# A change to a kernel

A Trainium2 kernel in raw Bass. Each change is traced through the code before it is run; then its result is given, and at the end why.

## The inputs

From the reference program:

~~~python
D_MODEL = 1024
BATCH = 1
SEQ = 256
DEPTH = 2
N_META = 16
D_FF = 2816
NORM_EPS = 1e-6
RET_HEADS = 4
RET_DK = 128
RET_DV = 128
RET_CHUNK = 128
GDN_HEADS = 4
GDN_DK = 128
GDN_DV = 128
GDN_CONV = 4
GDN_CHUNK = 64
GDN_QKV = 2 * GDN_HEADS * GDN_DK + GDN_HEADS * GDN_DV
SWA_HEADS = 8
SWA_KV_HEADS = 2
SWA_DH = 64
SWA_WINDOW = 128
SB_HEADS = 8
SB_DH = 64
ATT_BLOCK = 128
AB_WIDTHS = (RET_HEADS * RET_DK, RET_HEADS * RET_DK, RET_HEADS * RET_DV, RET_HEADS * RET_DV,
             GDN_QKV, GDN_HEADS * GDN_DV, GDN_HEADS, GDN_HEADS)
AB_IN = 2 * RET_HEADS * RET_DK + 2 * RET_HEADS * RET_DV + GDN_QKV + GDN_HEADS * GDN_DV + 2 * GDN_HEADS
AB_OUT = RET_HEADS * RET_DV + GDN_HEADS * GDN_DV
CD_WIDTHS = (SWA_HEADS * SWA_DH, SWA_KV_HEADS * SWA_DH, SWA_KV_HEADS * SWA_DH,
             SB_HEADS * SB_DH, SB_HEADS * SB_DH, SB_HEADS * SB_DH)
CD_IN = SWA_HEADS * SWA_DH + 2 * SWA_KV_HEADS * SWA_DH + 3 * SB_HEADS * SB_DH
_drawn_inputs = setup_inputs
def setup_inputs(seed: int = 0) -> dict:
    key = jax.random.key(seed)
    ks = jax.random.split(key, 16)
    f32 = jnp.float32
    n_even = (DEPTH + 1) // 2
    n_odd = DEPTH // 2
    def dense(k, shape, fan_in):
        return jax.random.normal(k, shape, f32) * fan_in ** -0.5
    x = jax.random.normal(ks[0], (BATCH, SEQ, D_MODEL), f32)
    meta_tokens = jax.random.normal(ks[1], (N_META, D_MODEL), f32)
    norm_gains = 1.0 + 0.01 * jax.random.normal(ks[2], (DEPTH, 6, D_MODEL), f32)
    ffn_w_gate = dense(ks[3], (DEPTH, 2, D_MODEL, D_FF), D_MODEL)
    ffn_w_up = dense(ks[4], (DEPTH, 2, D_MODEL, D_FF), D_MODEL)
    ffn_w_down = dense(ks[5], (DEPTH, 2, D_FF, D_MODEL), D_FF)
    ab_w_in = dense(ks[6], (n_even, D_MODEL, AB_IN), D_MODEL)
    ab_conv_w = dense(ks[7], (n_even, GDN_CONV, GDN_QKV), GDN_CONV)
    ab_a_log = jnp.log(jax.random.uniform(ks[8], (n_even, GDN_HEADS), f32, 1.0, 16.0))
    dt = jnp.exp(jax.random.uniform(ks[9], (n_even, GDN_HEADS), f32, math.log(1e-3), math.log(1e-1)))
    ab_dt_bias = dt + jnp.log(-jnp.expm1(-dt))
    ab_out_norm = 1.0 + 0.01 * jax.random.normal(ks[10], (n_even, GDN_DV), f32)
    ab_w_out = dense(ks[11], (n_even, AB_OUT, D_MODEL), AB_OUT)
    cd_w_in = dense(ks[12], (n_odd, D_MODEL, CD_IN), D_MODEL)
    cd_sinks = jax.random.normal(ks[13], (n_odd, SWA_HEADS), f32)
    cd_w_out = dense(ks[14], (n_odd, CD_OUT, D_MODEL), CD_OUT)
    return {"x": x, "meta_tokens": meta_tokens, "norm_gains": norm_gains,
            "ffn_w_gate": ffn_w_gate, "ffn_w_up": ffn_w_up, "ffn_w_down": ffn_w_down,
            "ab_w_in": ab_w_in, "ab_conv_w": ab_conv_w, "ab_a_log": ab_a_log, "ab_dt_bias": ab_dt_bias,
            "ab_out_norm": ab_out_norm, "ab_w_out": ab_w_out,
            "cd_w_in": cd_w_in, "cd_sinks": cd_sinks, "cd_w_out": cd_w_out}
def setup_inputs(seed=0):
    import zlib
    import numpy as np
    out = dict(_drawn_inputs(seed))
    spreads = {}
    factors = {'ab_out_norm': 8.0, 'cd_sinks': 8.0}
    for name, (base, spread) in spreads.items():
        noise = np.random.default_rng([zlib.crc32(name.encode()), seed]).standard_normal(out[name].shape)
        drawn = base * np.exp(spread * noise) if base else spread * noise
        out[name] = __import__('jax').numpy.asarray(drawn.astype(out[name].dtype))
    for name, factor in factors.items():
        out[name] = (out[name] * factor).astype(out[name].dtype)
    return out
~~~

## The kernel

This version passes the check below. Parts that the changes do not touch are left out, as marked.

~~~python
from contextlib import ExitStack
import concourse.bass as bass
from concourse import mybir
import numpy as np
F32 = mybir.dt.float32
F32R = mybir.dt.float32r
ALU = mybir.AluOpType
ACT = mybir.ActivationFunctionType
AX = mybir.AxisListType
P = 128
N_META = 16
SEQ = 256
T = N_META + SEQ
D = 1024
KD = D // P
FF = 2816
KF = FF // P
EPS = 1e-6
CB = 256
KH = KF // 2
RAW = KH * CB
NRAW = 4
NW = 2
NPAIR = FF // CB
NBLK = D // CB
BANK = 512
LN_HALF = float(np.log(0.5))
LN_QSCALE = float(-0.5 * np.log(128.0))
EXP_SET = "natural_log_exp_and_others"
SILU_SET = "silu_and_others"
AB_IN = 4104
CD_IN = 2304
AB_CHUNKS = AB_IN // CB
CD_CHUNKS = CD_IN // CB
# ... lines 35 to 38 left out
TP = 2 * P + TAIL
# ... lines 40 to 44 left out
HS, DH = 8, 64
# ... lines 46 to 49 left out
HS, DH = 8, 64
# ... lines 51 to 54 left out
HS, DH = 8, 64
# ... lines 56 to 90 left out
class Steps:
    def __init__(self, engine, sem):
        self.engine, self.sem, self.n, self.loop = engine, sem, 0, 0
    def done(self, ins):
        ins.then_inc(self.sem, 1)
        self.n += 1
        self.engine.wait_ge(self.sem, self.n + self.loop)
    def enter(self, i, steps):
        self.loop, self.until = i * steps, self.n + steps
    def leave(self, steps, count):
        assert self.n == self.until
        self.n += steps * (count - 1)
        self.loop = 0
def build(nc, a, c, out):
# ... lines 105 to 108 left out
    def sb(name, free, dtype=F32, parts=P):
        size = 4
        for n in free:
            size *= n
        t = at(name, [parts, *free], dtype, place[0])
        place[0] += size + (-size) % 64
        return t
    def sem(name):
        return ctx.enter_context(nc.semaphore(name))
    with ctx:
        raw = sb("raw", [NRAW, RAW])
        w_hi = sb("w_hi", [NW, RAW], F32R)
        w_lo = sb("w_lo", [NW, RAW], F32R)
        hT = sb("hT", [KD, T])
        yT = sb("yT", [KD, T])
        u_hi = sb("u_hi", [KD, T], F32R)
        u_lo = sb("u_lo", [KD, T], F32R)
        ss = sb("ss", [T])
        lnv = sb("lnv", [T])
        rstd = sb("rstd", [2, T])
        ident = sb("ident", [P])
        ones = sb("ones", [P])
        gains = sb("gains", [12 * KD])
# ... lines 132 to 134 left out
        convw = sb("convw", [4 * 12])
        w_ba = sb("w_ba", [KD, 2 * HG])
        dt4 = sb("dt4", [HG])
        alog4 = sb("alog4", [HG])
        out_norm = sb("out_norm", [1])
        scratch = place[0]
# ... lines 141 to 147 stand in the diff
        x_tok = at("x_tok", [P, 3, D], F32, arena)
        g_tok = at("g_tok", [12 * KD, P], F32, arena + 3 * D * 4)
        o_tok = at("o_tok", [P, 2, D], F32, arena)
        cw_tok = at("cw_tok", [4 * 12, P], F32, arena + 3 * D * 4 + P * 4)
# ... lines 152 to 196 left out
        sbq = sb("sbq", [HS // 2, T])
        sbk = sb("sbk", [HS // 2, T])
        sbv = sb("sbv", [HS // 2, T])
        cq = sb("cq", [HS // 2, TP])
        kdup = sb("kdup", [2, T])
        cv = sb("cv", [T])
        window = sb("window", [3, T])
        before = sb("before", [SBW])
# ... lines 205 to 216 left out
        ps = ctx.enter_context(nc.psum_tensor("ps", [P, 8, BANK], F32))
# ... lines 218 to 220 left out
        s_gT = sem("gains_transposed")
        s_gains = sem("gains_ready")
        s_xT = sem("input_transposed")
        s_raw = [sem(f"raw_loaded_{i}") for i in range(NRAW)]
        s_hi = sem("hi_split")
        s_lo = sem("lo_split")
# ... lines 227 to 238 stand in the diff
        s_ulo = sem("u_lo_ready")
        s_act = sem("act_step")
        s_dve = sem("dve_step")
# ... lines 242 to 244 left out
        s_cwT = sem("conv_weights_transposed")
        s_cwc = sem("conv_weights_copied")
# ... lines 247 to 309 left out
        s_cdc = sem("cd_chunk_copied")
# ... lines 311 to 349 left out
        subs, n, f = [], 0, 0
        for kind, layer in SUBLAYERS:
# ... lines 352 to 355 left out
        def rows(n):
            for kind, b, _, _ in subs:
                if b <= n < b + SIZES[kind]:
                    return KH if kind == "ffn" and n - b >= 2 * NPAIR else KD
        def gain(layer, s, m):
            g = (layer * 6 + s) * KD + m
# ... lines 362 to 367 stand in the diff
            return 4 - 4 * (j % 2)
        XB = 2
        @block.sync
        def _(sp):
            sp.dma_start(ident[:, :], c["c_ident"]).then_inc(s_const, 16)
            sp.dma_start(x_tok[:, 0, :], a["x"][0, 0:P, :]).then_inc(s_in, 16)
            sp.dma_start(x_tok[:, 1, :], a["x"][0, P:2 * P, :]).then_inc(s_in, 16)
            sp.dma_start(x_tok[0:N_META, 2, :], a["meta_tokens"]).then_inc(s_in, 16)
            sp.dma_start(cw_tok[:, :], a["ab_conv_w"][0].rearrange("k (m p) -> (k m) p", p=P)).then_inc(s_in, 16)
            sp.dma_start(g_tok[:, :], a["norm_gains"].rearrange("l s (m p) -> (l s m) p", p=P)).then_inc(s_in, 16)
# ... lines 378 to 381 left out
            for k, (kind, b, layer, f) in enumerate(subs):
# ... lines 383 to 405 left out
                if kind == "ab":
                    w_in = a["ab_w_in"][0].rearrange("(k p) c -> p k c", p=P)
                    w_out = a["ab_w_out"][0].rearrange("(k p) c -> p k c", p=P)
                    for n, c0 in enumerate(AB_ORDER):
                        load(b + n, w_in[:, :, c0:c0 + CB])
                        if n == 4:
                            sp.wait_ge(s_used, NW + b + 1)
                            sp.dma_start(rope[:, :, :], c["c_rope"]).then_inc(s_tab, 16)
                            sp.dma_start(decay[:, :, :], c["c_decay"]).then_inc(s_tab, 16)
                    for blk in range(NBLK):
                        load(b + AB_CHUNKS + blk, w_out[:, :, blk * CB:(blk + 1) * CB])
                if kind == "cd":
                    w_in = a["cd_w_in"][0].rearrange("(k p) c -> p k c", p=P)
                    w_out = a["cd_w_out"][0].rearrange("(k p) c -> p k c", p=P)
                    for n in range(CD_CHUNKS):
# ... lines 421 to 426 stand in the diff
                            for h in range(4):
                                sp.dma_start(sinks2[h * TAIL:(h + 1) * TAIL, :],
                                             a["cd_sinks"][:, 2 * h:2 * h + 2].to_broadcast([TAIL, 2])).then_inc(s_cdtab, 16)
                    for blk in range(NBLK):
                        load(b + CD_CHUNKS + blk, w_out[:, :, blk * CB:(blk + 1) * CB])
            for t in range(2):
                sp.wait_ge(s_oc, 2 * t + 2)
                sp.dma_start(out[0, t * P:(t + 1) * P, :], o_tok[:, t, :]).then_inc(s_out, 16)
# ... lines 435 to 442 stand in the diff
                        pool.memset(t[:, :, T:TP], 0.0).then_inc(s_pads, 1)
# ... lines 444 to 449 stand in the diff
            step = Steps(act, s_act)
            def hi(n, i=0):
                if n >= n_chunks:
                    return
                act.wait_ge(s_raw[n % NRAW], 16 * (n // NRAW + 1) + i * 16)
# ... lines 455 to 489 stand in the diff
                act.activation(u_hi[:, m, :], yT[:, m, :], ACT.Copy).then_inc(s_mhi, 1)
            def out_projection(k, b):
                for blk in range(NBLK):
                    hi(b + blk + 2) if blk < 3 else None
                    y_block(k, blk, b + blk)
            def ab(k, b):
                act.preload_act_table_set(SILU_SET)
                for st in range(AB_CHUNKS + 2):
# ... lines 498 to 500 left out
                    if n in AB_GATES:
                        act.wait_ge(s_used, NW + b + n + 1)
                        to, m = (rg, n - 6) if n < 8 else (gz, n - 8)
# ... lines 504 to 516 left out
                    if n in AB_CONV:
                        act.wait_ge(s_conv, n + 1)
                        to, m = (gq, gk, gv)[n // 2], 2 * (n % 2)
                        act.activation(to[:, m:m + 2, 0:T], cacc[:, n % 2, :, :], ACT.Silu).then_inc(s_csilu, 1)
                    v = st - 12
                    if 0 <= v < 4:
# ... lines 523 to 526 left out
                        act.activation(l2r[:, :, :], l2r[:, :, :], ACT.Exp, scale=-0.5,
                                       bias=LN_QSCALE if v < 2 else 0.0).then_inc(s_l2r, 1)
# ... lines 529 to 560 left out
                for r in range(3):
                    for g, (lo_, hi_) in enumerate(GROUPS):
                        act.wait_ge(s_round, 3 * r + g + 1)
                        for z in range(2):
                            src = blocks(4 * g + z, lo_, hi_) if g < 2 else ps[:, 0, z * P:(z + 1) * P]
                            ins = act.activation(PP[:, z, lo_:hi_, :], src, ACT.Copy)
                        ins.then_inc(s_P, 1)
                for m in range(3):
                    for g, (lo_, hi_) in enumerate(GROUPS[:2]):
                        act.wait_ge(s_w1, 2 * m + g + 1)
                        act.activation(w1[:, lo_:hi_, :], blocks(4 * g, lo_, hi_), ACT.Copy).then_inc(s_w1c, 1)
                for t, (lo_, hi_) in enumerate(GROUPS):
                    act.wait_ge(s_vn, t + 1)
                    act.activation(vnew[:, 0:hi_ - lo_, :], blocks(1, lo_, hi_), ACT.Copy).then_inc(s_vnc, 1)
                    act.wait_ge(s_o, t + 1)
                    act.activation(O[:, lo_:hi_, :], blocks(2, lo_, hi_), ACT.Copy).then_inc(s_oc2, 1)
                act.wait_ge(s_oc2, 3)
                act.activation(PP[:, 0, :, :], O, ACT.Square).then_inc(s_osq, 1)
                act.wait_ge(s_oss, 1)
                step.done(act.activation(r9[:, :], r9[:, :], ACT.Ln, bias=EPS, scale=1.0 / P))
                act.activation(r9[:, :], r9[:, :], ACT.Exp, scale=-0.5).then_inc(s_ort, 1)
# ... lines 582 to 606 stand in the diff
                for t in range(3):
                    act.activation(sbv_tok[:, t, :], ps[:, 5 + t, :], ACT.Copy).then_inc(s_vTc, 1)
                def stick_scores(x):
# ... lines 610 to 612 left out
                    act.activation(zs[:, :, :], ps[:, 0:4, 0:SBW], ACT.Copy, scale=DH ** -0.5).then_inc(s_zc, 1)
# ... lines 614 to 616 left out
                    act.activation(sp1[:, :, :], sp1[:, :, :], ACT.Ln, bias=1.0).then_inc(s_sp, 1)
# ... lines 618 to 623 left out
                for u in range(UNITS):
                    n, keys = unit_shape(u)
                    act.wait_ge(s_wm, u + 1)
                    for m in range(n):
                        act.activation(unit_probs(u)[:, m, :], unit_probs(u)[:, m, :], ACT.Exp,
                                       bias=wmx[:, u % 2, 0, m:m + 1], accum_out=wmx[:, u % 2, 2, m:m + 1])
# ... lines 630 to 642 left out
                    src = ps[:, 6 + u % 2, :]
# ... lines 644 to 651 left out
                act.activation(u_hi[:, 0:4, :], yT[:, 0:4, :], ACT.Copy).then_inc(s_mhi, 1)
# ... lines 653 to 656 left out
                act.wait_ge(s_soc, 2)
                act.activation(u_hi[:, 4:8, :], yT[:, 4:8, :], ACT.Copy).then_inc(s_mhi, 1)
# ... lines 659 to 685 stand in the diff
                else:
                    cd(k, b)
                post_norm(k, kind)
        @block.vector
        def _(dve):
# ... lines 691 to 696 stand in the diff
                dve.wait_ge(s_hi, n + 1 + i * 4)
# ... lines 698 to 715 stand in the diff
                    dve.tensor_tensor(ss[:, :], y_sq[:, q % 2, 0, :], y_sq[:, q % 2, 1, :], ALU.add).then_inc(s_ss, 1)
# ... lines 717 to 722 stand in the diff
                for m in range(KD + 1):
                    if m < KD:
                        dve.scalar_tensor_tensor(yT[:, m, :], hT[:, m, :], gain(layer, norm_of(k), m), rstd[:, 1, :],
                                                 ALU.mult, ALU.mult).then_inc(s_u32, 1)
                    if m:
# ... lines 728 to 743 stand in the diff
                dve.tensor_tensor(u_lo[:, m, :], yT[:, m, :], u_hi[:, m, :].bitcast(F32), ALU.subtract).then_inc(s_mlo, 1)
            def out_projection(k, b):
                for blk in range(NBLK):
                    lo(b + blk + 2) if blk < 3 else None
                    add_squares(k, blk)
            def conv(n):
                for m in range(2):
                    src, tile_ = ps[:, 2 * (n % 2) + m, :], 2 * n + m
# ... lines 752 to 762 left out
            def ab(k, b):
                for st in range(AB_CHUNKS + 2):
# ... lines 765 to 780 left out
                    if n in AB_ROT:
# ... lines 782 to 784 left out
                        to, m = (rq, rk)[(n - 10) // 2], 2 * (n % 2)
# ... lines 786 to 878 left out
                for r in range(1, 4):
                    for g, (lo_, hi_) in enumerate(GROUPS):
                        dve.wait_ge(s_round, 3 * r + g + 1)
                        for z in range(2):
                            src = blocks(4 * g + 2 + z, lo_, hi_) if g < 2 else ps[:, 2, z * P:(z + 1) * P].unsqueeze(1)
# ... lines 884 to 916 left out
                dve.tensor_reduce(r9[:, :], PP[:, 0, :, :], AX.X, ALU.add).then_inc(s_oss, 1)
                dve.wait_ge(s_ort, 1)
                dve.tensor_tensor(O, O, over(r9[:, :], [P, 9, P]), ALU.mult).then_inc(s_on, 1)
                dve.wait_ge(s_ot, 1)
                for t, (c0, n) in enumerate(TOK):
                    src = blocks(4 + t, 0, 4) if t < 2 else \
                        ps[:, 6, 0:P].rearrange("p (h t) -> p h t", t=TAIL)[:, :, 0:n]
                    ins = dve.scalar_tensor_tensor(yT[:, 4:8, c0:c0 + n], src, out_norm[:, :], gz[:, :, c0:c0 + n],
                                                   ALU.mult, ALU.mult)
                ins.then_inc(s_m32, 1)
# ... lines 927 to 934 stand in the diff
                for u in range(UNITS):
                    n, keys = unit_shape(u)
                    t = (0, 1, 1, 2)[u]
                    sink = (sinks8[:, 0, :], sinks8[:, 1, 0:4], sinks8[:, 1, 4:8], sinks2[:, :])[u]
                    neg_max, sink_exp, total, sink_arg = (wmx[:, u % 2, z, 0:n] for z in range(4))
                    dve.wait_ge(s_ws, u + 1)
                    if u >= 2:
                        dve.wait_ge(s_wt, u - 1)
                    for m0, src in unit_scores(u):
                        w = src.shape[1]
                        ins = dve.scalar_tensor_tensor(unit_probs(u)[:, m0:m0 + w, :], src, DH ** -0.5,
                                                       window[:, t:t + 1, 0:keys].to_broadcast([P, w, keys]),
                                                       ALU.mult, ALU.add)
                    step.done(ins)
                    step.done(dve.tensor_reduce(neg_max, unit_probs(u), AX.X, ALU.max))
                    step.done(dve.tensor_tensor(neg_max, neg_max, sink, ALU.max))
                    step.done(dve.tensor_tensor(sink_arg, sink, neg_max, ALU.subtract))
                    dve.tensor_scalar(neg_max, neg_max, -1.0, None, ALU.mult).then_inc(s_wm, 1)
                    dve.wait_ge(s_we, u + 1)
                    step.done(dve.tensor_tensor(total, total, sink_exp, ALU.add))
                    step.done(dve.reciprocal(total, total))
                    dve.tensor_tensor(unit_probs(u), unit_probs(u), over(total, [P, n, keys]), ALU.mult).then_inc(s_wp, 1)
                split_lo(2)
                for x in range(2):
                    dve.wait_ge(s_zc, x + 1)
                    step.done(dve.tensor_scalar(lb[:, :, :], zs[:, :, :], 0.0, None, ALU.min))
                    dve.wait_ge(s_sp, x + 1)
                    step.done(dve.tensor_tensor(lb[:, :, :], lb[:, :, :], sp1[:, :, :], ALU.subtract))
                    step.done(dve.tensor_tensor(lm[:, :, :], lb[:, :, :], zs[:, :, :], ALU.subtract))
                    valid = before[:, :].unsqueeze(1).to_broadcast([P, 4, SBW])
                    dve.tensor_tensor(lm[:, :, :], lm[:, :, :], valid, ALU.mult).then_inc(s_lm, 1)
                    dve.wait_ge(s_cum, x + 1)
                    dve.tensor_tensor(zs[:, :, :], lb[:, :, :], ps[:, 4:8, 0:SBW], ALU.add).then_inc(s_aw, 1)
                    dve.wait_ge(s_ae, x + 1)
# ... lines 969 to 1010 stand in the diff
                    dve.tensor_copy(o_tok[:, t, g * BANK:(g + 1) * BANK], ps[:, 2 + 2 * t + g, :]).then_inc(s_oc, 1)
# ... lines 1012 to 1018 stand in the diff
                        if ready and m == 0:
                            ready(kk)
                        w = slice(kk * CB + m * P, kk * CB + m * P + P)
                        wh, wl = w_hi[:, n % NW, w], w_lo[:, n % NW, w]
                        o = ps[:, bank + m, 0:T]
# ... lines 1024 to 1042 stand in the diff
            def out_projection(b, half0):
                for blk in range(NBLK):
# ... lines 1045 to 1062 stand in the diff
                                o = ps[h * TAIL:h * TAIL + w, 7, 8 * t:8 * t + 8]
# ... lines 1064 to 1069 stand in the diff
                            pe.wait_ge(s_rot, n - 11)
                        for m in range(2):
                            ins = mm(ps[:, 4 + m, 0:T], swap[:, :], qraw[:, m, :])
# ... lines 1073 to 1215 left out
                    ins.then_inc(s_o, 1)
                pe.wait_ge(s_on, 1)
                for q in range(9):
# ... lines 1219 to 1229 stand in the diff
                for t, (k0, _) in enumerate(SB_TILES):
                    for m in range(4):
                        ins = pe.transpose(ps[:, 5 + t, m * P:(m + 1) * P], sbv[:, m, k0:k0 + P], ident[:, :])
                ins.then_inc(s_vT, 1)
                pe.wait_ge(s_cdpad, 1)
                def half(s):
                    return slice(s * DH, (s + 1) * DH)
                def window_scores(u):
                    if u:
                        pe.wait_ge(s_wm, u)
                    for h in range(HS):
                        s_, t_ = h % 2, h // 2
                        q, kk = cq[half(s_), t_, :], kdup[half(s_), h // 4, :]
# ... lines 1243 to 1250 left out
                for u in range(UNITS):
# ... lines 1252 to 1256 left out
                    for m in range(n):
                        src = unit_probs(u)[:, m, :]
# ... lines 1259 to 1270 left out
                    for h in range(HS):
                        s_, t_, g_ = h % 2, h // 2, slice(h // 4 * DH, h // 4 * DH + DH)
# ... lines 1273 to 1295 left out
                for x in range(2):
# ... lines 1297 to 1309 left out
                    for h in range(4 * x, 4 * x + 4):
                        for j, (k0, q0) in enumerate(SB_TILES):
                            ins = mm(ps[half(h % 2), 4 + h // 2 % 2, q0:T], sbv_tok[:, j, h * DH:(h + 1) * DH],
                                     zs[:, h % 4, offs[j]:offs[j] + T - q0], j == 0, j == 2)
                    ins.then_inc(s_so, 1)
# ... lines 1315 to 1336 stand in the diff
                    pair(b, f, NPAIR - 2)
                    pair(b, f, NPAIR - 1)
                    for blk in range(NBLK):
                        for half in range(2):
# ... lines 1341 to 1351 stand in the diff
                    pe.wait_ge(s_h, KD // 2 * len(subs) + 2 * g + 2)
                    for m in range(4):
                        src = hT[:, 4 * g + m, N_META + t * P:N_META + (t + 1) * P]
                        ins = pe.transpose(ps[:, 2 + 2 * t + g, m * P:(m + 1) * P], src, ident[:, :])
# ... lines 1356 to 1369 left out
~~~

## The check

Each version is built for the chip and then run in the instruction-level simulator with its race detector on. The run must end, and the outputs must be finite and agree with the reference within bounds. A version can fail by a data race, a semaphore race, a deadlock, NaN or inf, wrong values, a read of memory that it has not written, or a refusal by the build. The simulator fills memory that was never written with NaN and refuses most reads of bytes that still belong to an earlier tile.

## Change 1, to the kernel above

~~~diff
--- before.py
+++ after.py
@@ -141,7 +141,7 @@
         gates = sb("gates", [2, 2, T])
         prod = sb("prod", [2, 2, T])
         y_sq = sb("y_sq", [2, 2, T])
-        h_sq = sb("h_sq", [2, 2, T])
+        h_sq = sb("h_sq", [KD // 2, 2, T])
         arena = place[0]
         hid_hi = at("hid_hi", [P, KF, T], F32R, arena)
         hid_lo = at("hid_lo", [P, KF, T], F32R, arena + KF * T * 4)
@@ -227,12 +227,19 @@
         s_used = sem("chunk_used")
         s_silu = sem("silu_ready")
         s_hid = sem("hidden_ready")
+        s_prod = sem("hidden_product_ready")
+        s_hhi = sem("hidden_hi_ready")
+        s_gs = sem("gate_scaled")
+        s_ytile = sem("last_output_tile_but_one")
+        s_ysq0 = sem("first_tile_squared")
         s_ysq = sem("y_squared")
         s_ss = sem("y_squares_added")
         s_ysum = sem("y_sum_ready")
         s_h = sem("h_group_ready")
         s_hsq = sem("h_squared")
+        s_hadd = sem("h_squares_added")
         s_hsum = sem("h_squares_summed")
+        s_pool = sem("pool_step")
         s_rstd = sem("rstd_ready")
         s_u32 = sem("u32_ready")
         s_uhi = sem("u_hi_ready")
@@ -362,6 +369,10 @@
             return gains[:, g:g + 1]
         def norm_of(k):
             return 2 * (k % 3)
+        def sum_bank(kind):
+            return 7 if kind == "cd" else 1
+        def rstd_two(slot):
+            return rstd[:, slot:slot + 1, :].to_broadcast([P, 2, T])
         def two(b):
             return ps[:, b:b + 2, 0:T]
         def pair_banks(j):
@@ -421,6 +432,7 @@
                         load(b + n, w_in[:, :, n * CB:(n + 1) * CB])
                         if n == 4:
                             sp.wait_ge(s_used, NW + b + 1)
+                            sp.wait_ge(s_hsum, k + 1)
                             sp.dma_start(window[:, :, :], c["c_window"]).then_inc(s_cdtab, 16)
                             sp.dma_start(before[:, :], c["c_before"]).then_inc(s_cdtab, 16)
                             sp.dma_start(sinks8[:, 1, :], a["cd_sinks"].to_broadcast([P, HS])).then_inc(s_cdtab, 16)
@@ -435,8 +447,14 @@
             sp.wait_ge(s_out, 32)
         @block.gpsimd
         def _(pool):
+            step = Steps(pool, s_pool)
             pool.memset(ones[:, :], 1.0).then_inc(s_ones, 1)
-            for kind, b, _, _ in subs:
+            for k, (kind, b, _, _) in enumerate(subs):
+                if kind != "ab":
+                    for g in range(1, KD // 2):
+                        pool.wait_ge(s_hsq, KD // 2 * k + g + 1)
+                        step.done(pool.tensor_tensor(h_sq[:, 0, :, :], h_sq[:, 0, :, :], h_sq[:, g, :, :], ALU.add))
+                    pool.tensor_tensor(h_sq[:, 0, 0, :], h_sq[:, 0, 0, :], h_sq[:, 0, 1, :], ALU.add).then_inc(s_hadd, 1)
                 if kind == "ab":
                     pool.wait_ge(s_used, NW + b + 1)
                     for t in (gq, gk, gv):
@@ -444,6 +462,7 @@
                     pool.memset(ba[:, :, :], 0.0).then_inc(s_pads, 1)
                 if kind == "cd":
                     pool.wait_ge(s_used, NW + b + 1)
+                    pool.wait_ge(s_hsum, k + 1)
                     pool.memset(cq[:, :, T:TP], 0.0).then_inc(s_cdpad, 1)
         @block.scalar
         def _(act):
@@ -455,35 +474,51 @@
                 act.wait_ge(s_used, n + 1 + i * 4)
                 act.activation(w_hi[:, n % NW, 0:rows(n) * CB], raw[:, n % NRAW, 0:rows(n) * CB], ACT.Copy)\
                     .then_inc(s_hi, 1)
-            def silu(b, f, j, i=0):
-                act.wait_ge(s_used, NW + b + 2 * j + 1 + i * 4)
-                act.wait_ge(s_hid, NPAIR * f + j + 1 + i * 2)
-                act.activation(gates[:, j % 2, :, :], two(pair_banks(j)), ACT.Silu).then_inc(s_silu, 1)
+            def silu(f, j, i=0):
+                act.wait_ge(s_gs, NPAIR * f + j + 1 + i * 2)
+                act.activation(gates[:, j % 2, :, :], gates[:, j % 2, :, :], ACT.Silu).then_inc(s_silu, 1)
+            def hidden_hi(f, j, i=0):
+                act.wait_ge(s_prod, 2 + NPAIR * f + j + 1 + i * 2)
+                act.activation(hid_hi[:, bass.ds(i * 4 + 2 * j, 2), :], prod[:, j % 2, :, :], ACT.Copy).then_inc(s_hhi, 1)
             def y_block(k, blk, n):
-                q = NBLK * k + blk
-                act.wait_ge(s_used, NW + n + 1)
-                act.activation(yT[:, 2 * blk:2 * blk + 2, :], two(2 * blk), ACT.Copy)
+                q, layer = NBLK * k + blk, subs[k][2]
                 if q >= 2:
                     act.wait_ge(s_ss, q - 1)
-                act.activation(y_sq[:, q % 2, :, :], two(2 * blk), ACT.Square).then_inc(s_ysq, 1)
-            def inverse_root(slot, log_scale):
-                step.done(act.activation(lnv[:, :], ps[:, slot, 0:T], ACT.Ln, bias=EPS, scale=1.0 / D))
+                last = blk == NBLK - 1
+                if last:
+                    act.wait_ge(s_ytile, k + 1)
+                    act.activation(y_sq[:, q % 2, 0, :], ps[:, 2 * blk, 0:T], ACT.Square).then_inc(s_ysq0, 1)
+                    act.activation(yT[:, 2 * blk, :], ps[:, 2 * blk, 0:T], ACT.Copy,
+                                   scale=gain(layer, norm_of(k) + 1, 2 * blk))
+                act.wait_ge(s_used, NW + n + 1)
+                if last:
+                    act.activation(y_sq[:, q % 2, 1, :], ps[:, 2 * blk + 1, 0:T], ACT.Square).then_inc(s_ysq, 1)
+                else:
+                    act.activation(y_sq[:, q % 2, :, :], two(2 * blk), ACT.Square).then_inc(s_ysq, 1)
+                for m in range(2 * blk + last, 2 * blk + 2):
+                    act.activation(yT[:, m, :], ps[:, m, 0:T], ACT.Copy, scale=gain(layer, norm_of(k) + 1, m))
+            def inverse_root(slot, bank, log_scale):
+                step.done(act.activation(lnv[:, :], ps[:, bank, 0:T], ACT.Ln, bias=EPS, scale=1.0 / D))
                 act.activation(rstd[:, slot, :], lnv[:, :], ACT.Exp, bias=log_scale, scale=-0.5).then_inc(s_rstd, 1)
             def post_norm(k, kind):
                 act.wait_ge(s_ysum, k + 1)
-                inverse_root(0, LN_HALF if kind == "ffn" else 0.0)
-            def pre_norm(k):
+                inverse_root(0, 0, LN_HALF if kind == "ffn" else 0.0)
+            def pre_norm(k, kind, layer, b):
                 for g in range(KD // 2):
-                    q = KD // 2 * k + g
-                    act.wait_ge(s_h, q + 1)
-                    if q >= 2:
-                        act.wait_ge(s_hsum, q - 1)
-                    act.activation(h_sq[:, q % 2, :, :], hT[:, 2 * g:2 * g + 2, :], ACT.Square).then_inc(s_hsq, 1)
-                act.wait_ge(s_hsum, KD // 2 * (k + 1))
-                inverse_root(1, 0.0)
-                for m in range(KD):
-                    act.wait_ge(s_u32, KD * k + m + 1)
-                    act.activation(u_hi[:, m, :], yT[:, m, :], ACT.Copy).then_inc(s_uhi, 1)
+                    act.wait_ge(s_h, KD // 2 * k + g + 1)
+                    if kind != "ab":
+                        for m in (2 * g, 2 * g + 1):
+                            act.activation(u_hi[:, m, :], hT[:, m, :], ACT.Copy, scale=gain(layer, norm_of(k), m))\
+                                .then_inc(s_uhi, 1)
+                    act.activation(h_sq[:, g, :, :], hT[:, 2 * g:2 * g + 2, :], ACT.Square).then_inc(s_hsq, 1)
+                if kind != "ab":
+                    hi(b + 1)
+                act.wait_ge(s_hsum, k + 1)
+                inverse_root(1, sum_bank(kind), 0.0)
+                if kind == "ab":
+                    for m in range(KD):
+                        act.wait_ge(s_u32, m + 1)
+                        act.activation(u_hi[:, m, :], yT[:, m, :], ACT.Copy).then_inc(s_uhi, 1)
             def split_hi(half):
                 act.wait_ge(s_m32, half + 1)
                 m = slice(4 * (half % 2), 4 * (half % 2) + 4)
@@ -582,25 +617,8 @@
                 split_hi(1)
                 out_projection(k, b + AB_CHUNKS)
             def cd(k, b):
-                for st in range(CD_CHUNKS + 1):
+                for st in range(1, CD_CHUNKS + 1):
                     hi(b + st + 1)
-                    n = st - 1
-                    if n < 0:
-                        continue
-                    act.wait_ge(s_used, NW + b + n + 1)
-                    bank = 2 * (n % 2)
-                    if n < 2:
-                        ins = act.activation(cq[:, 2 * n:2 * n + 2, 0:T], two(bank), ACT.Copy)
-                    elif n == 2:
-                        for head in range(2):
-                            for half in range(2):
-                                act.activation(kdup[half * DH:(half + 1) * DH, head, :],
-                                               ps[head * DH:(head + 1) * DH, bank, 0:T], ACT.Copy)
-                        ins = act.activation(cv[:, :], ps[:, bank + 1, 0:T], ACT.Copy)
-                    else:
-                        to, m = (sbq, sbk, sbv)[(n - 3) // 2], 2 * ((n - 3) % 2)
-                        ins = act.activation(to[:, m:m + 2, :], two(bank), ACT.Copy)
-                    ins.then_inc(s_cdc, 1)
                 act.wait_ge(s_vT, 1)
                 act.activation(cv_tok[:, 0:2, :], ps[:, 4, 0:2 * P].rearrange("p (t c) -> p t c", c=P), ACT.Copy)
                 act.activation(cv_tok[0:16, 2, :], ps[0:16, 4, 2 * P:3 * P], ACT.Copy)
@@ -659,27 +677,30 @@
                 out_projection(k, b + CD_CHUNKS)
             act.preload_act_table_set(EXP_SET)
             hi(0)
+            act.wait_ge(s_gains, 1)
             for k, (kind, b, layer, f) in enumerate(subs):
-                pre_norm(k)
+                pre_norm(k, kind, layer, b)
                 if kind == "ffn":
                     act.preload_act_table_set(SILU_SET)
-                    hi(b + 1)
                     hi(b + 2)
+                    silu(f, 0)
                     with act.Fori(0, (NPAIR - 3) // 2) as i:
                         for s in (1, 2):
                             hi(b + 2 * s + 1, i)
-                            silu(b, f, s - 1, i)
+                            hidden_hi(f, s - 1, i)
                             hi(b + 2 * s + 2, i)
+                            silu(f, s, i)
                     for s in range(NPAIR - 2, NPAIR + NBLK):
                         hi(b + 2 * s + 1)
                         if s <= NPAIR:
-                            silu(b, f, s - 1)
-                            if s == NPAIR:
-                                act.preload_act_table_set(EXP_SET)
+                            hidden_hi(f, s - 1)
                         else:
-                            blk = s - NPAIR - 1
-                            y_block(k, blk, b + 2 * s - 1)
+                            y_block(k, s - NPAIR - 1, b + 2 * s - 1)
                         hi(b + 2 * s + 2)
+                        if s < NPAIR:
+                            silu(f, s)
+                        if s == NPAIR - 1:
+                            act.preload_act_table_set(EXP_SET)
                     y_block(k, NBLK - 1, b + SIZES[kind] - 1)
                 elif kind == "ab":
                     ab(k, b)
@@ -691,6 +712,7 @@
             step = Steps(dve, s_dve)
             dve.sem_inc(s_lo, NRAW)
             dve.sem_inc(s_hid, 2)
+            dve.sem_inc(s_prod, 2)
             def lo(n, i=0):
                 if n >= n_chunks:
                     return
@@ -698,18 +720,24 @@
                 src, dst = raw[:, n % NRAW, 0:rows(n) * CB], w_lo[:, n % NW, 0:rows(n) * CB]
                 dve.tensor_tensor(dst, src, w_hi[:, n % NW, 0:rows(n) * CB].bitcast(F32), ALU.subtract)\
                     .then_inc(s_lo, 1)
-            def hidden(b, f, j, i=0):
+            def scale_gate(b, f, j, i=0):
+                dve.wait_ge(s_used, NW + b + 2 * j + 1 + i * 4)
+                dve.wait_ge(s_prod, NPAIR * f + j + 1 + i * 2)
+                dve.tensor_tensor(gates[:, j % 2, :, :], two(pair_banks(j)), rstd_two(1), ALU.mult).then_inc(s_gs, 1)
+            def product(b, f, j, i=0):
                 dve.wait_ge(s_used, NW + b + 2 * j + 2 + i * 4)
                 dve.wait_ge(s_silu, NPAIR * f + j + 1 + i * 2)
                 dve.wait_ge(s_hid, NPAIR * f + j + 1 + i * 2)
                 step.done(dve.tensor_tensor(prod[:, j % 2, :, :], gates[:, j % 2, :, :], two(pair_banks(j) + 2), ALU.mult))
+                dve.tensor_tensor(prod[:, j % 2, :, :], prod[:, j % 2, :, :], rstd_two(1), ALU.mult).then_inc(s_prod, 1)
+            def hidden_lo(f, j, i=0):
+                dve.wait_ge(s_hhi, NPAIR * f + j + 1 + i * 2)
                 to = bass.ds(i * 4 + 2 * j, 2)
-                step.done(dve.tensor_copy(hid_hi[:, to, :], prod[:, j % 2, :, :]))
                 dve.tensor_tensor(hid_lo[:, to, :], prod[:, j % 2, :, :], hid_hi[:, to, :].bitcast(F32), ALU.subtract)\
                     .then_inc(s_hid, 1)
             def add_squares(k, blk):
                 q = NBLK * k + blk
-                dve.wait_ge(s_ysq, q + 1)
+                dve.wait_ge(s_ysq0, k + 1) if blk == NBLK - 1 else dve.wait_ge(s_ysq, q + 1)
                 if blk == 0:
                     if k:
                         dve.wait_ge(s_ysum, k)
@@ -717,6 +745,7 @@
                 else:
                     dve.wait_ge(s_ss, q)
                     step.done(dve.tensor_tensor(ss[:, :], ss[:, :], y_sq[:, q % 2, 0, :], ALU.add))
+                    dve.wait_ge(s_ysq, q + 1)
                     dve.tensor_tensor(ss[:, :], ss[:, :], y_sq[:, q % 2, 1, :], ALU.add).then_inc(s_ss, 1)
             def normed_input(k, layer):
                 dve.wait_ge(s_rstd, 2 * k + 1)
@@ -728,16 +757,25 @@
                         dve.wait_ge(s_uhi, KD * k + m)
                         dve.tensor_tensor(u_lo[:, m - 1, :], yT[:, m - 1, :], u_hi[:, m - 1, :].bitcast(F32),
                                           ALU.subtract).then_inc(s_ulo, 1)
-            def update_h(k, layer):
-                dve.wait_ge(s_rstd, 2 * k + 2)
-                for g in range(KD // 2):
-                    for m in (2 * g, 2 * g + 1):
-                        ins = dve.scalar_tensor_tensor(yT[:, m, :], yT[:, m, :], gain(layer, norm_of(k) + 1, m),
-                                                       rstd[:, 0, :], ALU.mult, ALU.mult)
-                        if m % 2:
-                            step.done(ins)
-                    dve.tensor_tensor(hT[:, 2 * g:2 * g + 2, :], hT[:, 2 * g:2 * g + 2, :], yT[:, 2 * g:2 * g + 2, :],
-                                      ALU.add).then_inc(s_h, 1)
+            def update_h(g):
+                m = slice(2 * g, 2 * g + 2)
+                step.done(dve.tensor_tensor(yT[:, m, :], yT[:, m, :], rstd_two(0), ALU.mult))
+                dve.tensor_tensor(hT[:, m, :], hT[:, m, :], yT[:, m, :], ALU.add).then_inc(s_h, 1)
+            def input_lo(k, layer, g):
+                for m in (2 * g, 2 * g + 1):
+                    dve.wait_ge(s_uhi, KD * k + m + 1)
+                    dve.scalar_tensor_tensor(u_lo[:, m, :], hT[:, m, :], gain(layer, norm_of(k), m),
+                                             u_hi[:, m, :].bitcast(F32), ALU.mult, ALU.subtract).then_inc(s_ulo, 1)
+            def make_input(k, kind, layer):
+                if k:
+                    dve.wait_ge(s_rstd, 2 * k)
+                for g in range(KD // 2 + 1):
+                    if k and g < KD // 2:
+                        update_h(g)
+                    if g and kind in ("ffn", "cd"):
+                        input_lo(k, layer, g - 1)
+                if kind == "ab":
+                    normed_input(k, layer)
             def split_lo(half):
                 dve.wait_ge(s_mhi, half + 1)
                 m = slice(4 * (half % 2), 4 * (half % 2) + 4)
@@ -927,8 +965,26 @@
                 split_lo(1)
                 out_projection(k, b + AB_CHUNKS)
             def cd(k, b):
-                for st in range(CD_CHUNKS + 1):
+                lo(b + 1)
+                dve.wait_ge(s_rstd, 2 * k + 1)
+                for st in range(1, CD_CHUNKS + 1):
                     lo(b + st + 1)
+                    n = st - 1
+                    dve.wait_ge(s_used, NW + b + n + 1)
+                    bank = 2 * (n % 2)
+                    if n < 2:
+                        ins = dve.tensor_tensor(cq[:, 2 * n:2 * n + 2, 0:T], two(bank), rstd_two(1), ALU.mult)
+                    elif n == 2:
+                        for head in range(2):
+                            src = slice(head * DH, (head + 1) * DH)
+                            for half in range(2):
+                                dve.tensor_tensor(kdup[half * DH:(half + 1) * DH, head, :], ps[src, bank, 0:T],
+                                                  rstd[src, 1, :], ALU.mult)
+                        ins = dve.tensor_tensor(cv[:, :], ps[:, bank + 1, 0:T], rstd[:, 1, :], ALU.mult)
+                    else:
+                        to, m = (sbq, sbk, sbv)[(n - 3) // 2], 2 * ((n - 3) % 2)
+                        ins = dve.tensor_tensor(to[:, m:m + 2, :], two(bank), rstd_two(1), ALU.mult)
+                    ins.then_inc(s_cdc, 1)
                 dve.wait_ge(s_cdtab, 16 * 7)
                 step.done(dve.tensor_copy(sinks8[:, 0, :].rearrange("p (s a) -> p s a", s=2),
                                           sinks8[:, 1, :].rearrange("p (a s) -> p s a", s=2)))
@@ -969,42 +1025,51 @@
                     dve.tensor_tensor(zs[:, :, :], zs[:, :, :], valid, ALU.mult).then_inc(s_am, 1)
                 split_lo(3)
                 out_projection(k, b + CD_CHUNKS)
+            dve.wait_ge(s_gT, 1)
+            dve.tensor_copy(gains[:, :], ps[:, 0, 0:12 * KD]).then_inc(s_gains, 1)
+            dve.wait_ge(s_cwT, 1)
+            dve.tensor_copy(convw[:, :], ps[:, 1, 0:4 * 12]).then_inc(s_cwc, 1)
+            dve.wait_ge(s_gains, 1)
             for g in range(2):
                 dve.wait_ge(s_xT, 3 * g + 3)
                 for t, (n, c0) in enumerate(((P, N_META), (P, N_META + P), (N_META, 0))):
                     src = ps[:, XB + 2 * t + g, 0:4 * n].rearrange("p (m t) -> p m t", m=4)
                     ins = dve.tensor_copy(hT[:, 4 * g:4 * g + 4, c0:c0 + n], src)
                 ins.then_inc(s_h, 2)
-            dve.wait_ge(s_gT, 1)
-            step.done(dve.tensor_copy(gains[:, :], ps[:, 0, 0:12 * KD]))
-            dve.wait_ge(s_cwT, 1)
-            dve.tensor_copy(convw[:, :], ps[:, 1, 0:4 * 12]).then_inc(s_cwc, 1)
             lo(0)
             for k, (kind, b, layer, f) in enumerate(subs):
-                normed_input(k, layer)
+                make_input(k, kind, layer)
                 if kind == "ffn":
                     lo(b + 1)
                     lo(b + 2)
+                    dve.wait_ge(s_rstd, 2 * k + 1)
+                    scale_gate(b, f, 0)
                     with dve.Fori(0, (NPAIR - 3) // 2) as i:
-                        step.enter(i, 4)
+                        step.enter(i, 2)
                         for s in (1, 2):
                             lo(b + 2 * s + 1, i)
-                            hidden(b, f, s - 1, i)
+                            product(b, f, s - 1, i)
                             lo(b + 2 * s + 2, i)
-                    step.leave(4, (NPAIR - 3) // 2)
+                            scale_gate(b, f, s, i)
+                            hidden_lo(f, s - 1, i)
+                    step.leave(2, (NPAIR - 3) // 2)
                     for s in range(NPAIR - 2, NPAIR + NBLK):
                         lo(b + 2 * s + 1)
                         if s <= NPAIR:
-                            hidden(b, f, s - 1)
+                            product(b, f, s - 1)
                         else:
                             add_squares(k, s - NPAIR - 1)
                         lo(b + 2 * s + 2)
+                        if s < NPAIR:
+                            scale_gate(b, f, s)
+                        if s <= NPAIR:
+                            hidden_lo(f, s - 1)
                     add_squares(k, NBLK - 1)
                 elif kind == "ab":
                     ab(k, b)
                 else:
                     cd(k, b)
-                update_h(k, layer)
+            make_input(len(subs), "none", 0)
             for t in range(2):
                 for g in range(2):
                     dve.wait_ge(s_oT, 2 * t + g + 1)
@@ -1012,7 +1077,7 @@
         @block.tensor
         def _(pe):
             pe.sem_inc(s_used, NW)
-            def tiles(n, bank, rhs_hi, rhs_lo, i=0, first=True, last=True, ready=None):
+            def tiles(n, bank, rhs_hi, rhs_lo, i=0, first=True, last=True, ready=None, final=False):
                 pe.wait_ge(s_lo, NRAW + n + 1 + i * 4)
                 for m in range(2):
                     for kk in range(rows(n)):
@@ -1024,19 +1089,42 @@
                         pe.matmul(o, wh, rhs_hi[:, kk, :], start=first and kk == 0, stop=False)
                         pe.matmul(o, wh, rhs_lo[:, kk, :], start=False, stop=False)
                         ins = pe.matmul(o, wl, rhs_hi[:, kk, :], start=False, stop=last and kk == rows(n) - 1)
+                    if final and m == 0:
+                        ins.then_inc(s_ytile, 1)
                 ins.then_inc(s_used, 1)
-            def pair(b, f, j, i=0, ready=None):
-                pe.wait_ge(s_hid, NPAIR * f + j + 1 + i * 2)
-                tiles(b + 2 * j, pair_banks(j), u_hi, u_lo, i, ready=ready)
+            def first_tiles(k, n, bank):
+                pe.wait_ge(s_lo, NRAW + n + 1)
+                for g in range(KD // 2 + 1):
+                    for lo_pass, g_ in ((False, g), (True, g - 1)):
+                        if not 0 <= g_ < KD // 2:
+                            continue
+                        for kk in (2 * g_, 2 * g_ + 1):
+                            pe.wait_ge(s_ulo if lo_pass else s_uhi, KD * k + kk + 1)
+                            for m in range(2):
+                                w = slice(kk * CB + m * P, kk * CB + m * P + P)
+                                wh, wl = w_hi[:, n % NW, w], w_lo[:, n % NW, w]
+                                o = ps[:, bank + m, 0:T]
+                                if lo_pass:
+                                    ins = pe.matmul(o, wh, u_lo[:, kk, :], start=False, stop=kk == KD - 1,
+                                                    skip_group_check=True)
+                                else:
+                                    pe.matmul(o, wh, u_hi[:, kk, :], start=kk == 0, stop=False, skip_group_check=True)
+                                    pe.matmul(o, wl, u_hi[:, kk, :], start=False, stop=False, skip_group_check=True)
+                ins.then_inc(s_used, 1)
+            def pair(b, f, j, i=0):
+                pe.wait_ge(s_prod, NPAIR * f + j + 1 + i * 2)
+                tiles(b + 2 * j, pair_banks(j), u_hi, u_lo, i)
                 tiles(b + 2 * j + 1, pair_banks(j) + 2, u_hi, u_lo, i)
-            def pre_norm_sum(k):
-                for g in range(KD // 2):
-                    q = KD // 2 * k + g
-                    pe.wait_ge(s_hsq, q + 1)
-                    for m in range(2):
-                        ins = pe.matmul(ps[:, 1, 0:T], ones[:, :], h_sq[:, q % 2, m, :],
-                                        start=g == 0 and m == 0, stop=g == KD // 2 - 1 and m == 1)
-                    ins.then_inc(s_hsum, 1)
+            def pre_norm_sum(k, kind):
+                o = ps[:, sum_bank(kind), 0:T]
+                if kind != "ab":
+                    pe.wait_ge(s_hadd, sum(s_[0] != "ab" for s_ in subs[:k + 1]))
+                    ins = pe.matmul(o, ones[:, :], h_sq[:, 0, 0, :], start=True, stop=True)
+                else:
+                    for m in range(KD):
+                        pe.wait_ge(s_hsq, KD // 2 * k + m // 2 + 1)
+                        ins = pe.matmul(o, ones[:, :], h_sq[:, m // 2, m % 2, :], start=m == 0, stop=m == KD - 1)
+                ins.then_inc(s_hsum, 1)
             def post_norm_sum(k):
                 pe.wait_ge(s_ss, NBLK * (k + 1))
                 pe.matmul(ps[:, 0, 0:T], ones[:, :], ss[:, :], start=True, stop=True).then_inc(s_ysum, 1)
@@ -1045,18 +1133,18 @@
                     def ready(kk):
                         if kk % 4 == 0:
                             pe.wait_ge(s_mlo, half0 + kk // 4 + 1)
-                    tiles(b + blk, 2 * blk, u_hi, u_lo, ready=ready if blk == 0 else None)
+                    tiles(b + blk, 2 * blk, u_hi, u_lo, ready=ready if blk == 0 else None, final=blk == NBLK - 1)
             def mm(o, lhsT, rhs, start=True, stop=True):
                 return pe.matmul(o, lhsT, rhs, start=start, stop=stop, skip_group_check=True)
-            def ab(k, b, ready):
+            def ab(k, b):
                 for n in range(AB_CHUNKS):
                     if n >= 2:
                         if n - 2 in AB_CONV:
                             pe.wait_ge(s_conv, n - 1)
                         else:
                             pe.wait_ge(s_evac, n - 7)
-                    tiles(b + n, 2 * (n % 2), u_hi, u_lo, ready=ready if n == 0 else None)
                     if n == 0:
+                        first_tiles(k, b, 0)
                         pe.wait_ge(s_const, 16 * 8)
                         for t, (c0, w) in enumerate(TOK):
                             for h in range(HG if t == 2 else 1):
@@ -1064,6 +1152,8 @@
                                 for kk in range(KD):
                                     ins = mm(o, yT[:, kk, c0:c0 + w], w_ba[:, kk, :], kk == 0, kk == KD - 1)
                         ins.then_inc(s_ba, 1)
+                    else:
+                        tiles(b + n, 2 * (n % 2), u_hi, u_lo)
                     if n - 1 in AB_ROT:
                         pe.wait_ge(s_evac, n - 6)
                         if n > 11:
@@ -1219,11 +1309,15 @@
                     ins = pe.transpose(ps[:, 4 + q // 4, q % 4 * P:(q % 4 + 1) * P], O[:, q, :], ident[:, :])
                 ins.then_inc(s_ot, 1)
                 out_projection(b + AB_CHUNKS, 0)
-            def cd(k, b, ready):
+            def cd(k, b):
                 for n in range(CD_CHUNKS):
                     if n >= 2:
                         pe.wait_ge(s_cdc, n - 1)
-                    tiles(b + n, 2 * (n % 2), u_hi, u_lo, ready=ready if n == 0 else None)
+                    if n == 0:
+                        first_tiles(k, b, 0)
+                        pre_norm_sum(k, "cd")
+                    else:
+                        tiles(b + n, 2 * (n % 2), u_hi, u_lo)
                 pe.wait_ge(s_cdc, CD_CHUNKS)
                 for t, (c0, n) in enumerate(TOK):
                     pe.transpose(ps[0:n, 4, t * P:(t + 1) * P], cv[:, c0:c0 + n], ident[:, :])
@@ -1315,22 +1409,24 @@
                 out_projection(b + CD_CHUNKS, 2)
             pe.wait_ge(s_const, 16)
             pe.wait_ge(s_in, 80)
+            pe.transpose(ps[:, 0, 0:12 * KD], g_tok[:, :], ident[0:12 * KD, 0:12 * KD]).then_inc(s_gT, 1)
+            pe.transpose(ps[:, 1, 0:4 * 12], cw_tok[:, :], ident[0:4 * 12, 0:4 * 12]).then_inc(s_cwT, 1)
             for g in range(2):
                 for t, n in enumerate((P, P, N_META)):
                     for m in range(4):
                         src = x_tok[0:n, t, (4 * g + m) * P:(4 * g + m + 1) * P]
                         ins = pe.transpose(ps[:, XB + 2 * t + g, m * n:(m + 1) * n], src, ident[0:n, 0:n])
                     ins.then_inc(s_xT, 1)
-            pe.transpose(ps[:, 0, 0:12 * KD], g_tok[:, :], ident[0:12 * KD, 0:12 * KD]).then_inc(s_gT, 1)
-            pe.transpose(ps[:, 1, 0:4 * 12], cw_tok[:, :], ident[0:4 * 12, 0:4 * 12]).then_inc(s_cwT, 1)
             pe.wait_ge(s_ones, 1)
             pe.wait_ge(s_cwc, 1)
+            pe.wait_ge(s_h, KD // 2)
             for k, (kind, b, layer, f) in enumerate(subs):
-                pre_norm_sum(k)
-                def ready(kk):
-                    pe.wait_ge(s_ulo, KD * k + kk + 1)
                 if kind == "ffn":
-                    pair(b, f, 0, ready=ready)
+                    pe.wait_ge(s_prod, NPAIR * f + 1)
+                    first_tiles(k, b, pair_banks(0))
+                    pre_norm_sum(k, kind)
+                    tiles(b + 1, pair_banks(0) + 2, u_hi, u_lo)
+                    pe.wait_ge(s_rstd, 2 * k + 1)
                     with pe.Fori(0, (NPAIR - 3) // 2) as i:
                         pair(b, f, 1, i)
                         pair(b, f, 2, i)
@@ -1341,11 +1437,12 @@
                             pe.wait_ge(s_hid, 2 + NPAIR * f + NPAIR - 1 + half)
                             h = slice(half * KH, (half + 1) * KH)
                             tiles(b + 2 * NPAIR + 2 * blk + half, 2 * blk, hid_hi[:, h, :], hid_lo[:, h, :],
-                                  first=half == 0, last=half == 1)
+                                  first=half == 0, last=half == 1, final=blk == NBLK - 1 and half == 1)
                 elif kind == "ab":
-                    ab(k, b, ready)
+                    pre_norm_sum(k, kind)
+                    ab(k, b)
                 else:
-                    cd(k, b, ready)
+                    cd(k, b)
                 post_norm_sum(k)
             for t in range(2):
                 for g in range(2):
~~~

### Trace

1. The diff, hunk by hunk.
- `h_sq` grows to `[4, 2, T]`; `arena` moves up 4352 bytes.
- New semaphores `s_prod`, `s_hhi`, `s_gs`, `s_ytile`, `s_ysq0`, `s_hadd`, `s_pool`.
- `sum_bank` (7 for cd, else 1), `rstd_two`.
- SP and Pool wait `s_hsum >= k + 1` before the cd tables and `cq` pads.
- Pool adds the `h_sq` slots for ffn and cd.
- ACT: `silu` in place, `hidden_hi`, `y_block` folds the gain, `pre_norm` writes `u_hi` from `hT`; cd evacuation removed.
- DVE: `scale_gate`, `product`, `hidden_lo`, `update_h`, `input_lo`, cd evacuation with `rstd`; gains copy moved first.
- PE: `first_tiles`, `final`, `pre_norm_sum(k, kind)`, new waits on `s_h`, `s_rstd`, `s_prod`.

2. Constants. KD 8, NBLK 4, NPAIR 11, NW 2. `norm_of(k) = 2 * (k % 3)` and DEPTH 2 give ffn, ab, ffn, ffn, cd, ffn. `pair_banks(j)`: even j uses banks 4,5 and 6,7; odd j uses 0,1 and 2,3. The SBUF total cannot be formed; the lines are left out.

3. Start. PE transposes gains into bank 0, conv weights into bank 1, x into banks 2 to 7. DVE reads bank 0 after `s_gT`, bank 1 after `s_cwT`. Do `first_tiles` writes to banks 4,5 hit the x copies? `pe.wait_ge(s_h, KD // 2)` needs both increments of 2, and closes it. ACT reads `gains` after `act.wait_ge(s_gains, 1)`.

4. `s_h`, `s_rstd`, `s_hsum`. `s_h` is 4 after x; `update_h` at k=1 gives 5 to 8, matching `KD // 2 * k + g + 1`. After k=6 it is 28, matching the final wait `4*6 + 2g + 2` = 26, 28. `s_rstd`: pre-norm gives 2k+1, post-norm 2k+2, which `make_input(k+1)` awaits. `s_hsum` now rises once per sublayer, and all waits are `k + 1`.

5. `s_uhi`, `s_ulo`. Eight each per sublayer. At k=1 `act.wait_ge(s_u32, m + 1)`: only ab calls `normed_input`, so `s_u32` runs 1 to 8. `input_lo` at k=2 waits 17 to 24. Hi plus lo: `u_lo = hT*gain - u_hi`, correct; `rstd[1]` is applied per token after the matmul, on gate before Silu and on up after.

6. Pool. k=0 waits `s_hsq` 2, 3, 4; `s_hadd` counts 1,-,2,3,4,5, as the PE sum computes. Operands are SBUF only. Does ACT overwrite `h_sq` at k+1 early? It waits `s_h`, which follows `s_rstd` 2k+2, which follows ACT's own wait on `s_hsum`. Whether `h_sq` bytes are reused by cd tensors is in lines left out; the new `s_hsum` waits cover `window` and the pads, and DVE's `cq` writes follow `s_rstd` 2k+1.

7. FFN start, deadlock test. PE: `first_tiles(b)`, `pre_norm_sum`, `tiles(b+1)`. ACT `hi(b+1)` waits `s_used >= b+2`; chunks through b-1 give NW + b = b+2, met. `hi(b+2)` needs b+3, given by `first_tiles`. DVE `scale_gate(0)` waits `s_used` b+3 and `s_prod` 11f+1, met with the seed 2 plus 11f. Bank 1 is reused by pair 1 only after `pe.wait_ge(s_rstd, 2 * k + 1)`.

8. FFN loop, f=0. `s_prod` is j+3 after `product(j)`. `pair(j)` and `scale_gate(j)` wait j+1, i.e. `product(j-2)`, which frees those banks and the `gates` slot. `hidden_hi(j)` waits j+3. `product(j)` waits `s_hid` j+1, i.e. `hidden_lo(j-2)`, freeing `prod`. Trip i=0, s=1: `hi(b+3)` needs chunk b+1 used; `hidden_hi(0)` needs `product(0)`, which follows `lo(b+3)`; `hi(b+4)` needs chunk b+2, which needs `lo(b+2)`; no cycle. One `step.done` per `product` gives 2 per trip, matching `enter(i, 2)`. Four trips cover j=0..7; s=9,10,11 cover 8,9,10. Down block 0 waits `s_hid` 12 (`hidden_lo(9)`), freeing banks 0 to 3; banks 4 to 7 follow the wait for 13.

9. cd. `first_tiles` into banks 0,1, the sum into bank 7. DVE waits `s_rstd` 9, then reads per chunk after `s_used`. The `kdup` ops take one PSUM and one SBUF input, both starting at `src`, so the two-SBUF-input quadrant rule of the Trainium skill, VectorE: DVE Perf Modes, is not engaged. Bank 7 is rewritten only after `s_cdc` 9. The removed block carried the waits on `s_used`, now on DVE.

10. `y_block`, increments. Before the change the `yT` copy came first and the Square carrying `s_ysq` came after. Now, for the last block, the order is: Square bank 6 (`s_ysq0`), copy bank 6 to `yT[:, 6]`, Square bank 7 (`s_ysq`), copy bank 7 to `yT[:, 7]`. For earlier blocks the copies also follow the Square. None of the copies carries an increment.

11. Who reads `yT` next? `update_h(g)` on DVE, after `s_rstd >= 2k+2`. That increment rides the Exp in `inverse_root`, which follows `step.done` on the Ln. Are the copies complete by then? The chain holds no increment of a copy itself; it relies on a later ACT instruction. The Trainium skill, PSUM — Partial Sum Buffer, states that the ScalarE queue is strict FIFO and that increments attached to an engine instruction fire on completion. The Ln and Exp are engine instructions behind the copies in that queue, so `yT` is ordered to that extent. The same holds for the `u_hi` and `h_sq` writes.

12. PSUM bank 0. `post_norm_sum` writes `ps[:, 0]` after `s_ss >= 4(k+1)`. The block-0 copies read bank 0 and precede the Squares of blocks 1 to 3, whose `s_ysq` gate `s_ss`. Ordered through the same FIFO. Banks 6,7: the next `first_tiles` waits `s_uhi`, later on ACT.

13. Last block: ACT reads bank 6 after `s_ytile` while PE writes bank 7; different banks. `s_ytile` rises on m=0's last matmul, once per sublayer. Does `ins` at m=0 carry one increment only? Yes; `s_used` rides m=1's. `add_squares` at blk 3 waits `s_ysq0`, then `s_ysq` q+1 before slot 1. `y_sq` reuse waits `s_ss` q-1.

14. Same-engine hazards on DVE. `update_h` uses `step.done` between its two ops. `input_lo` reads `hT` after `s_uhi`, which follows `s_h`. At k=1 `normed_input` overwrites `yT` after `s_rstd` 3, downstream of all `s_h`. `scale_gate` writes `gates` after `s_prod`. ACT's `lnv` is rewritten after `s_ysum`/`s_hsum`, far downstream. `rstd[1]` is rewritten at k+1 after all products. `u_lo`/`u_hi` overwrites at k+1 follow `s_ysum` from PE, whose matmuls complete in order.

15. ab. `pre_norm_sum` uses bank 1; `first_tiles` writes banks 0,1 after `s_uhi` 9, later than the Ln read. The `w_ba` matmuls read `yT` after `s_ulo` 16, past `s_u32` 8. At ffn after a sublayer, ACT's Ln on bank 0 and PE's sum into bank 1 differ in bank.

16. Weighing. Counts agree and no wait cycle appears. The riskiest new access is `update_h` reading `yT` from increment-less copies; it is closed by `dve.wait_ge(s_rstd, 2 * k)`, behind ACT's FIFO. Space and scratch aliasing are unprinted. The forecast is a pass.

Verdict before the run: it passes the check (chance of passing: 66 in 100).

### Result

The version passed the check.

## Why change 1 passed

A near version deadlocked:

~~~text
DeadlockException: Deadlock detected!
simulate(): machine quiescent with 46 timeline(s) still parked — deadlock:
  core 0 I-1618: parked on SemWait { wait: SyncWait { sync_type: semaphore, id: 118, ant_name: Some("last_output_tile_but_one"), wait_mode: sem_ge_imm, wait_value: Some(6), wait_reg: None }, receive_overhead_ns: 8 }
  core 0 I-2998: parked on SemWait { wait: SyncWait { sync_type: semaphore, id: 119, ant_name: Some("first_tile_squared"), wait_mode: sem_ge_imm, wait_value: Some(6), wait_reg: None }, receive_overhead_ns: 11 }
[cut]
~~~

From that version to this one:

~~~diff
--- before.py
+++ after.py
@@ -966,4 +966,5 @@
                 out_projection(k, b + AB_CHUNKS)
             def cd(k, b):
+                lo(b + 1)
                 dve.wait_ge(s_rstd, 2 * k + 1)
                 for st in range(1, CD_CHUNKS + 1):
~~~

The weakest place is the weight-chunk counting at the start of the cd sublayer. The change starts both cd loops at `range(1, CD_CHUNKS + 1)`, which drops the `st = 0` trip. ACT regains `hi(b + 1)` inside `pre_norm`; DVE regains it only through the `lo(b + 1)` at the head of `cd`. The rule comes from the code: `tiles(n)` waits `s_lo >= NRAW + n + 1`, a plain count, so every chunk needs exactly one `lo`.

Without the line, `s_lo` is one short from chunk b+1 of cd on. For a while each `lo(n + 1)` supplies the count for `tiles(n)`, so cd and most of the last ffn still advance. At the end `lo` returns for `n >= n_chunks`, so `s_lo` stops at `NRAW + n_chunks - 1`, while the last `tiles` needs `NRAW + n_chunks`. That call is the `final` one at k=5, which would raise `s_ytile` to 6.

The message matches: I-1618 waits for `last_output_tile_but_one` >= 6, the wait of ACT in `y_block`, the only one on that new semaphore, and I-2998 waits for `first_tile_squared` >= 6, the wait of DVE in `add_squares`, again the only one. PE's own parked wait is not in the printed part. The unmet count would hang a chip as well (not run).

The trace in hindsight. The forecast was right, but the line that decides against the near version was never tested: step 9 traced cd's banks and `s_used` waits without counting `s_lo` or noting that `lo(b + 1)` replaces the dropped `st = 0` trip. Steps 7, 8 and 13 carried the forecast; their counts hold. Step 11 is false in "The same holds for the `u_hi` and `h_sq` writes": those carry their own increments, `s_uhi` and `s_hsq`. Step 2's sublayer order was inferred, as its lines are left out; the wait values of 6 fit six sublayers. The result settles space (step 2), and, for the simulator only, scratch aliasing (step 6) and the increment-less `yT` copies; the chip is not run.

To carry over. When a change peels the first trip off a producer loop (here `range(1, ...)` on both ACT and DVE), check on each engine that the peeled chunk is still produced once. Then compare the counting semaphore's final value with the last consumer's wait, since one missing increment may stall only at the kernel's end.
